# A change to a kernel

A Trainium2 kernel in Tile. Each change is traced through the code before it is run; then its result is given, and at the end why.

## The inputs

From the reference program:

~~~python
D_MODEL = 1024
BATCH = 1
SEQ = 512
DEPTH = 1
CTX_LEN = 256
GRID_W = 64
H_A = 8
DK_A = 128
DV_A = 128
W_A = H_A * DV_A
QKV_A = 2 * H_A * DK_A + W_A
CONV_W = 5
H_B = 4
DQK_B = 128
DV_B = 256
W_B = H_B * DV_B
CHUNK = 64
EPS = 1e-6
COL_NAMES = ('a_q', 'a_k', 'a_v', 'a_z', 'a_beta', 'a_alpha',
             'b_q', 'b_k', 'b_v', 'b_o', 'b_z', 'b_i', 'b_f',
             'g_a', 'g_b')
COL_SIZES = (H_A * DK_A, H_A * DK_A, W_A, W_A, 2 * H_A, 2 * H_A,
             H_B * DQK_B, H_B * DQK_B, W_B, W_B, W_B, 2 * H_B, 2 * H_B,
             D_MODEL, D_MODEL)
COL_OFFSETS = tuple(int(o) for o in np.cumsum(COL_SIZES)[:-1])
N_COLS = int(sum(COL_SIZES))
kernel_name = 'hybrid_deltanet_mlstm_prefix_dit'
_drawn_inputs = setup_inputs
def setup_inputs(seed: int = 0) -> dict:
    key = jax.random.key(seed)
    ks = jax.random.split(key, 20)
    f32 = jnp.float32
    def nrm(k, shape, s):
        return jax.random.normal(k, shape, f32) * s
    x = nrm(ks[0], (BATCH, SEQ, D_MODEL), 1.0)
    c = nrm(ks[1], (BATCH, D_MODEL), 1.0)
    ctx = nrm(ks[2], (BATCH, CTX_LEN, D_MODEL), 1.0)
    c_ctx = nrm(ks[3], (D_MODEL,), 1.0)
    ada_w = nrm(ks[4], (DEPTH, D_MODEL, 3 * D_MODEL), 0.5 * D_MODEL ** -0.5)
    ada_b = nrm(ks[5], (DEPTH, 3 * D_MODEL), 0.02)
    norm_g = 1.0 + nrm(ks[6], (DEPTH, D_MODEL), 0.02)
    w_in = nrm(ks[7], (DEPTH, D_MODEL, N_COLS), D_MODEL ** -0.5)
    conv_w = nrm(ks[8], (DEPTH, CONV_W, QKV_A), CONV_W ** -0.5)
    a_log = jnp.log(jax.random.uniform(ks[9], (DEPTH, 2, H_A), f32, 1.0, 16.0))
    dt = jnp.exp(jax.random.uniform(ks[10], (DEPTH, 2, H_A), f32,
                                    math.log(1e-3), math.log(1e-1)))
    dt_bias = dt + jnp.log(-jnp.expm1(-dt))
    norm_a_g = 1.0 + nrm(ks[11], (DEPTH, DV_A), 0.02)
    i_bias = nrm(ks[12], (DEPTH, 2, H_B), 0.1)
    f_bias = jnp.linspace(3.0, 6.0, H_B, dtype=f32) + nrm(ks[13], (DEPTH, 2, H_B), 0.1)
    norm_b_g = 1.0 + nrm(ks[14], (DEPTH, DV_B), 0.02)
    w_pa = nrm(ks[15], (DEPTH, W_A, D_MODEL), W_A ** -0.5)
    w_pb = nrm(ks[16], (DEPTH, W_B, D_MODEL), W_B ** -0.5)
    w_out = nrm(ks[17], (DEPTH, D_MODEL, D_MODEL), D_MODEL ** -0.5)
    final_g = 1.0 + nrm(ks[18], (D_MODEL,), 0.02)
    return {'x': x, 'c': c, 'ctx': ctx, 'c_ctx': c_ctx, 'ada_w': ada_w, 'ada_b': ada_b,
            'norm_g': norm_g, 'w_in': w_in, 'conv_w': conv_w, 'a_log': a_log,
            'dt_bias': dt_bias, 'norm_a_g': norm_a_g, 'i_bias': i_bias, 'f_bias': f_bias,
            'norm_b_g': norm_b_g, 'w_pa': w_pa, 'w_pb': w_pb, 'w_out': w_out,
            'final_g': final_g}
def setup_inputs(seed=0):
    import zlib
    import numpy as np
    out = dict(_drawn_inputs(seed))
    spreads = {}
    factors = {'c_ctx': 3.429,
     'ada_b': 4.939,
     'norm_g': 8.0,
     'a_log': 2.745,
     'norm_a_g': 25.98,
     'i_bias': 33.117,
     'norm_b_g': 41.47,
     'final_g': 8.394}
    for name, (base, spread) in spreads.items():
        noise = np.random.default_rng([zlib.crc32(name.encode()), seed]).standard_normal(out[name].shape)
        drawn = base * np.exp(spread * noise) if base else spread * noise
        out[name] = __import__('jax').numpy.asarray(drawn.astype(out[name].dtype))
    for name, factor in factors.items():
        out[name] = (out[name] * factor).astype(out[name].dtype)
    return out
~~~

## The kernel

This version passes the check below. Parts that the changes do not touch are left out, as marked.

~~~python
from contextlib import ExitStack
import concourse.bass as bass
import concourse.tile as tile
from concourse import mybir
from concourse.masks import make_identity
F32 = mybir.dt.float32
F32R = mybir.dt.float32r
AF = mybir.ActivationFunctionType
ALU = mybir.AluOpType
P = 128
D = 1024
KT = D // P
T = 512
TC = 256
TT = T + TC
NCH = TT // P
NCC = TC // P
NLC = T // P
GW = 64
GR = T // GW
HA = 8
HB = 4
DVB = 256
EPS = 1e-6
O_AQ, O_AK, O_AV, O_AZ, O_AB = 0, 1024, 2048, 3072, 4096
O_BQ, O_BK, O_BV, O_BO, O_BZ, O_BI = 4128, 4640, 5152, 6176, 7200, 8224
O_GA, O_GB = 8240, 9264
SEG = TC + 4
CW = TT + 4
def conv_col(ch):
    return ch * P if ch < NCC else SEG + (ch - NCC) * P
def hybrid(tc, x, c, ctx_in, c_ctx, ada_w, ada_b, norm_g, w_in, conv_w, a_log, dt_bias,
           norm_a_g, i_bias, f_bias, norm_b_g, w_pa, w_pb, w_out, final_g, out, dbg=None):
    nc = tc.nc
    es = ExitStack()
    const = es.enter_context(tc.tile_pool(name="const", bufs=1))
    hpool = es.enter_context(tc.tile_pool(name="hpool", bufs=1))
    wpool = es.enter_context(tc.tile_pool(name="wpool", bufs=2))
    dram = es.enter_context(tc.tile_pool(name="dram", bufs=1, space=bass.MemoryType.DRAM))
    ps_d = es.enter_context(tc.tile_pool(name="ps_d", bufs=3, space=bass.MemoryType.PSUM))
    ps_m = es.enter_context(tc.tile_pool(name="ps_m", bufs=4, space=bass.MemoryType.PSUM))
    ps_o = es.enter_context(tc.tile_pool(name="ps_o", bufs=1, space=bass.MemoryType.PSUM))
    def dump(name, t):
        if dbg and name in dbg:
            nc.sync.dma_start(dbg[name], t)
    def psd():
        return ps_d.tile([P, 512], F32, tag="d", name="psd")
    def psm():
        return ps_m.tile([P, 512], F32, tag="m", name="psm")
    def bc(ap, shape):
        return ap.broadcast_to(shape)
    def select(o, i, n, keep_ge):
        s = 1 if keep_ge else -1
        nc.gpsimd.affine_select(out=o, in_=i, pattern=[[0, n], [s, P]], compare_op=ALU.is_ge,
                                fill=0.0, base=0, channel_multiplier=-s)
    ident = const.tile([P, P], F32, name="ident")
    make_identity(nc, ident)
    ones = const.tile([P, P], F32, name="ones")
    nc.vector.memset(ones, 1.0)
    m_le = const.tile([P, P], F32, name="m_le")
    m_ge = const.tile([P, P], F32, name="m_ge")
    m_gt = const.tile([P, P], F32, name="m_gt")
    m_lt = const.tile([P, P], F32, name="m_lt")
    m_first = const.tile([P, P], F32, name="m_first")
    m_last = const.tile([P, P], F32, name="m_last")
    for m, st, base, cm, op in ((m_le, 1, 0, -1, ALU.is_ge), (m_ge, -1, 0, 1, ALU.is_ge),
                                (m_gt, -1, 0, 1, ALU.is_gt), (m_lt, 1, 0, -1, ALU.is_gt),
                                (m_first, 0, 0, 1, ALU.is_equal), (m_last, 0, 1 - P, 1, ALU.is_equal)):
        nc.gpsimd.affine_select(out=m, in_=ones, pattern=[[st, P]], compare_op=op, fill=0.0,
                                base=base, channel_multiplier=cm)
    neg1 = const.tile([P, P], F32, name="neg1")
    neg2 = const.tile([P, P], F32, name="neg2")
# ... lines 73 to 78 left out
    cpow = const.tile([P, 2], F32, name="cpow")
    nc.vector.memset(cpow[:, 0:1], -0.5)
    nc.vector.memset(cpow[:, 1:2], 0.5)
    hh = hpool.tile([P, KT, TT], F32R, name="hh")
    hl = hpool.tile([P, KT, TT], F32R, name="hl")
    xperm = x.rearrange("(r w) d -> w r d", w=GW)
    operm = out.rearrange("(r w) d -> w r d", w=GW)
    prm = const.tile([P, 51], F32, name="prm")
    cwt = const.tile([P, 120], F32, name="cwt")
    gbias = const.tile([P, 48], F32, name="gbias")
    alog = const.tile([P, 16], F32, name="alog")
    GS = const.tile([P, KT, 2], F32, name="GS")
    SH = const.tile([P, KT, 2], F32, name="SH")
    gate_row = const.tile([1, D], F32, name="gate_row")
    st = ExitStack()
    sp = st.enter_context(tc.tile_pool(name="start", bufs=1))
    prow = sp.tile([51, P], F32, name="prow")
    for r0, n, src in ((0, 24, ada_b[0].rearrange("(r p) -> r p", p=P)), (24, 8, norm_g[0].rearrange("(r p) -> r p", p=P)),
                       (32, 8, c[0].rearrange("(r p) -> r p", p=P)), (40, 8, c_ctx.rearrange("(r p) -> r p", p=P)),
                       (48, 1, norm_a_g), (49, 2, norm_b_g[0].rearrange("(r p) -> r p", p=P))):
        nc.sync.dma_start(prow[r0:r0 + n, :], src)
    xts = []
    xview = [xperm[16 * i:16 * i + 16] for i in range(NLC)] + [ctx_in[P * i:P * i + P, :] for i in range(NCC)]
    tok0 = [TC + P * i for i in range(NLC)] + [P * i for i in range(NCC)]
    for i in range(NCH):
        t = sp.tile([P, D], F32, name=f"xt{i}")
# ... lines 105 to 109 left out
    def load_ada(b):
        for k2 in range(4):
            t = wpool.tile([P, 2, 512], F32, tag="raw", name="ada_t", bufs=3)
            nc.sync.dma_start(t, adr[:, 2 * k2:2 * k2 + 2, b:b + 512])
            ada_t[b, k2] = t
    crow = sp.tile([120, P], F32, name="crow")
    nc.sync.dma_start(crow, conv_w[0].rearrange("k (r p) -> (k r) p", p=P))
    nc.vector.memset(gbias[:, 0:16], 0.0)
    for c0, n, src in ((16, 16, dt_bias), (32, 8, i_bias), (40, 8, f_bias)):
# ... lines 119 to 126 left out
    sc = sp.tile([P, KT, 2], F32, name="sc")
    nc.scalar.activation(sc, prm[:, 32:48].rearrange("p (s k) -> p k s", s=2), AF.Silu)
    norm_a = prm[:, 48:49]
    ss = sp.tile([P, NCH], F32, name="ss")
    rs = sp.tile([P, NCH], F32, name="rs")
    junk = sp.tile([P, D], F32, name="junk")
    xn = sp.tile([P, KT, TT], F32, name="xn")
    dg = []
    for i in range(NCH):
# ... lines 136 to 138 left out
        g = sp.tile([P, P], F32, name=f"dg{i}")
# ... lines 140 to 148 left out
    for bi, b in enumerate(ada_blocks):
        load_ada(b)
        pa = psd()
        for kt in range(KT):
            nc.tensor.matmul(pa[0:2, :], sc[:, kt, :], ada_t[b, kt // 2][:, kt % 2, :], start=kt == 0, stop=kt == KT - 1)
        row = sp.tile([2, 512], F32, tag="arow", name="arow", bufs=2)
# ... lines 155 to 166 left out
        else:
            g1 = sp.tile([P, 4, 2], F32, tag="g1", name="g1", bufs=2)
# ... lines 169 to 171 left out
            for kt in range(k0, k0 + 4):
                for s, t0, t1 in ((0, TC, TT), (1, 0, TC)):
                    xs = xn[:, kt, t0:t1]
                    nc.scalar.activation(hh[:, kt, t0:t1], xs, AF.Identity, bias=SH[:, kt, s:s + 1], scale=GS[:, kt, s:s + 1])
                    nc.vector.tensor_scalar(xs, xs, GS[:, kt, s:s + 1], SH[:, kt, s:s + 1], op0=ALU.mult, op1=ALU.add)
                    nc.vector.tensor_tensor(hl[:, kt, t0:t1], xs, hh[:, kt, t0:t1].bitcast(F32), op=ALU.subtract)
                dump(f"h{kt}", xn[:, kt, :])
    def load_w(src, c0, n=P):
        raw = wpool.tile([P, KT, n], F32, tag="raw", name="raw", bufs=3)
        nc.sync.dma_start(raw, src[:, c0:c0 + n].rearrange("(kt p) n -> p kt n", p=P))
        wh = wpool.tile([P, KT, n], F32R, tag="wh", name="wh")
        nc.scalar.copy(wh, raw)
        wl = wpool.tile([P, KT, n], F32R, tag="wl", name="wl")
        nc.vector.tensor_tensor(wl, raw, wh.bitcast(F32), op=ALU.subtract)
        return wh, wl
    win = w_in[0]
    def dense_ch(w, rh, rl, t0, t1):
        wh, wl = w
        ps = psd()
        o = ps[:, 0:t1 - t0]
        for kt in range(KT):
            nc.tensor.matmul(o, wh[:, kt, :], rh[:, kt, t0:t1], start=kt == 0, stop=False)
            nc.tensor.matmul(o, wh[:, kt, :], rl[:, kt, t0:t1], start=False, stop=False)
            nc.tensor.matmul(o, wl[:, kt, :], rh[:, kt, t0:t1], start=False, stop=kt == KT - 1)
        return o
    gcol = const.tile([P, NCH, 32], F32, name="gcol")
    EGC = const.tile([P, NCH, 16], F32, name="EGC")
    NEGC = const.tile([P, NCH, 16], F32, name="NEGC")
    EKD = const.tile([P, NCH, 16], F32, name="EKD")
    EGL = const.tile([P, NCH, 16], F32, name="EGL")
    KW = const.tile([P, NCH, 8], F32, name="KW")
    BB = const.tile([P, NCH, 8], F32, name="BB")
    EM = const.tile([P, NCH, 8], F32, name="EM")
    SCL = const.tile([P, NCH, 8], F32, name="SCL")
    rows_d = dram.tile([32, T], F32, name="rows_d")
    wg = sp.tile([P, KT, 48], F32, name="wg")
# ... lines 208 to 210 left out
    wg2 = sp.tile([P, KT, 96], F32R, name="wg2")
    nc.scalar.copy(wg2[:, :, 0:48], wg)
    nc.vector.tensor_tensor(wg2[:, :, 48:96], wg, wg2[:, :, 0:48].bitcast(F32), op=ALU.subtract)
    GT = sp.tile([P, NCH, 48], F32, name="GT")
    for half in range(2):
# ... lines 216 to 229 left out
    X = sp.tile([P, NCH, 24], F32, name="X")
    nc.vector.tensor_copy(X[:, :, 0:16], GT[:, :, 16:32])
    nc.vector.tensor_scalar(X[:, :, 16:24], GT[:, :, 40:48], -1.0, None, op0=ALU.mult)
    E = sp.tile([P, NCH, 24], F32, name="E")
    nc.vector.scalar_tensor_tensor(E, X, -1.0, X, op0=ALU.mult, op1=ALU.max)
    nc.scalar.activation(E, E, AF.Exp, scale=-1.0)
    S1 = sp.tile([P, NCH, 24], F32, name="S1")
    S2 = sp.tile([P, NCH, 24], F32, name="S2")
# ... lines 238 to 241 left out
    Q = sp.tile([P, NCH, 24], F32, name="Q")
# ... lines 243 to 247 left out
    SPX = sp.tile([P, NCH, 24], F32, name="SPX")
    nc.vector.scalar_tensor_tensor(SPX, Q, 2.0, X, op0=ALU.mult, op1=ALU.add)
    ea = sp.tile([P, 16], F32, name="ea")
    nc.scalar.activation(ea, alog, AF.Exp)
    nc.vector.tensor_scalar(ea, ea, -1.0, None, op0=ALU.mult)
    PKA = sp.tile([P, NCH, 96], F32, name="PKA")
    PKB = sp.tile([P, NCH, 96], F32, name="PKB")
    LF = sp.tile([P, NCH, 8], F32, name="LF")
# ... lines 256 to 264 left out
    RA = sp.tile([96, TT], F32, name="RA")
    RB = sp.tile([96, TT], F32, name="RB")
    MR = sp.tile([96, TT], F32, name="MR")
    nc.vector.memset(MR, 0.0)
    for pk, rr in ((PKA, RA), (PKB, RB)):
        for half in range(2):
# ... lines 271 to 281 left out
    MC = sp.tile([P, NCH, 8], F32, name="MC")
    for half in range(2):
# ... lines 284 to 287 left out
        sl = slice(3 * half, 3 * half + 3)
# ... lines 289 to 291 left out
    GG = sp.tile([P, 2, NCH, 8], F32, name="GG")
    L2 = sp.tile([P, 2, NCH, 4], F32, name="L2")
    M2 = sp.tile([P, 2, NCH, 4], F32, name="M2")
    for d in range(2):
        nc.vector.tensor_copy(GG[:, d], gcol[:, :, 8 * d:8 * d + 8])
        nc.vector.tensor_copy(L2[:, d], LF[:, :, 4 * d:4 * d + 4])
        nc.vector.tensor_copy(M2[:, d], MC[:, :, 4 * d:4 * d + 4])
    def v16(t):
        return t.rearrange("p c (d h) -> p d c h", d=2)
    def cums(masks, src, n):
        pt = psm()
        for d in range(2):
            nc.tensor.matmul(pt[:, n * d:n * d + n], masks[d], src[:, d].rearrange("p c h -> p (c h)"), start=d == 0, stop=d == 1)
        return pt[:, 0:2 * n].rearrange("p (d c h) -> p d c h", d=2, c=NCH)
# ... lines 306 to 313 left out
    mend = sp.tile([P, 2, NCH, 4], F32, name="mend")
    mprev = sp.tile([P, 2, NCH, 4], F32, name="mprev")
# ... lines 316 to 321 left out
    AA = sp.tile([P, 2, NCH, 4], F32, name="AA")
    INT = sp.tile([P, 2, NCH, 4], F32, name="INT")
    tmpk = sp.tile([P, 2, NCH, 4], F32, name="tmpk")
# ... lines 325 to 337 left out
    tmps = sp.tile([P, 2, NCH, 4], F32, name="tmps")
# ... lines 339 to 342 left out
    pk = sp.tile([P, NLC, 32], F32, name="pk")
# ... lines 344 to 350 left out
    rows = sp.tile([32, T], F32, name="rows")
# ... lines 352 to 356 left out
    ya_d = dram.tile([D, T], F32, name="ya_d")
    yb_d = dram.tile([D, T], F32, name="yb_d")
    ms = ExitStack()
    mx = ms.enter_context(tc.tile_pool(name="mx", bufs=1))
    def zeroed(name, shape):
        t = mx.tile(shape, F32, name=name)
        nc.gpsimd.memset(t, 0.0)
        return t
    NPAD = 2
    pads = [zeroed(f"pad{i}", [P, CW + 4]) for i in range(NPAD)]
    pad_n = [0]
    TCt = zeroed("TCt", [64, 32, 32])
    A1 = zeroed("A1", [P, NCH, P])
    B1 = zeroed("B1", [P, NCH, P])
    A2, B2 = A1, B1
    XFs = [[zeroed(f"XF{d}{i}", [P, NCH, P]) for d in range(2)] for i in range(1)]
    heads = {}
    def qkv(h):
        res = {}
        for ty, off in (("k", O_AK), ("v", O_AV), ("q", O_AQ)):
            w = load_w(win, off + P * h)
            pad = pads[pad_n[0] % NPAD]
            pad_n[0] += 1
            p0 = dense_ch(w, hh, hl, TC, TT)
            nc.scalar.copy(pad[:, SEG + 2:SEG + 2 + T].rearrange("p (r w) -> p r w", w=GW), p0.rearrange("p (w r) -> p r w", r=GR))
            if ty != "q":
                p1 = dense_ch(w, hh, hl, 0, TC)
                nc.scalar.copy(pad[:, 2:2 + TC], p1)
                a0, n = 0, CW
            else:
                a0, n = SEG, T
            ti = {"q": 0, "k": 8, "v": 16}[ty] + h
            acc = mx.tile([P, n], F32, tag="cv" + ty, name="cv" + ty, bufs=1 if ty == "v" else 2)
            nc.vector.tensor_scalar(acc, pad[:, a0:a0 + n], cwt[:, ti:ti + 1], None, op0=ALU.mult)
            for k in range(1, 5):
                nc.vector.scalar_tensor_tensor(acc, pad[:, a0 + k:a0 + k + n], cwt[:, 24 * k + ti:24 * k + ti + 1],
                                               acc, op0=ALU.mult, op1=ALU.add)
            nc.scalar.activation(acc, acc, AF.Silu)
            res[ty] = acc
            dump(f"{ty}{h}", acc)
        heads[h] = res
    def t2(name):
        return mx.tile([P, T], F32, tag="t2", name=name, bufs=5)
    def transposes(src, cols):
        pt = psm()
        for i, cl in enumerate(cols):
            nc.tensor.transpose(pt[:, P * i:P * i + P], src[:, cl:cl + P], ident)
        return pt
    LAT = [conv_col(ch) for ch in range(NCC, NCH)]
    CTXC = [conv_col(ch) for ch in range(NCC)]
    BATCH = ((0, 3), (3, 6))
    def dn_prep(h):
        r = heads[h]
        k, v, q = r["k"], r["v"], r["q"]
        KTm = mx.tile([P, NCH, P], F32, tag="KT", name="KTm", bufs=2)
        ssk = mx.tile([P, NCH], F32, tag="ssk", name="ssk", bufs=2)
        sjunk = mx.tile([P, P], F32, tag="junk", name="sjunk")
# ... lines 414 to 419 left out
        rk2 = mx.tile([P, NCH], F32, tag="rk2", name="rk2", bufs=2)
        nk = mx.tile([P, NCH], F32, tag="nk", name="nk", bufs=2)
# ... lines 422 to 424 left out
        C1 = mx.tile([P, 2, NCH], F32, tag="C1", name="C1", bufs=2)
        C1E = mx.tile([P, 2, NCH], F32, tag="C1E", name="C1E", bufs=2)
# ... lines 427 to 429 left out
        Vt = mx.tile([P, NCH, P], F32, tag="Vt", name="Vt", bufs=2)
        for b0, b1 in BATCH:
            pt = transposes(v, [conv_col(ch) for ch in range(b0, b1)])
            n = b1 - b0
            nc.vector.tensor_tensor(Vt[:, b0:b1, :], pt[:, 0:n * P].rearrange("p (c i) -> p c i", i=P),
                                    nk[:, b0:b1].unsqueeze(2).broadcast_to([P, n, P]), op=ALU.mult)
        Dm = mx.tile([P, NCH, P], F32, tag="Dm", name="Dm")
        GD = Dm
        PD = mx.tile([P, NLC, P], F32, tag="Pm1", name="PD")
        for b0, b1 in BATCH:
            n = b1 - b0
            mm = []
            for d in range(2):
                m = mx.tile([P, n, P], F32, tag="Mm", name="Mm", bufs=2)
# ... lines 444 to 460 left out
            for i, ch in enumerate(range(b0, b1)):
                cl = conv_col(ch)
                nc.tensor.matmul(pt[:, P * i:P * i + P], k[:, cl:cl + P], k[:, cl:cl + P], start=i == 0, stop=i == n - 1)
            nc.vector.tensor_tensor(GD[:, b0:b1, :].rearrange("p c i -> p (c i)"), pt[:, 0:n * P],
                                    Dm[:, b0:b1, :].rearrange("p c i -> p (c i)"), op=ALU.mult)
        for b in range(4):
            sl = slice(32 * b, 32 * b + 32)
            for d in range(2):
                nc.vector.tensor_tensor(TCt[32 * d:32 * d + 32, 6 * b:6 * b + 6, :], GD[sl, :, sl],
                                        C1[sl, d, :].unsqueeze(2).broadcast_to([32, NCH, 32]), op=ALU.mult)
        L = mx.tile([64, 32, 32], F32, tag="L", name="L")
        Y = mx.tile([64, 32, 32], F32, tag="Y", name="Y")
        nc.vector.transpose(L[0:32], TCt[0:32].rearrange("p l i -> p i l"))
        nc.vector.transpose(L[32:64].rearrange("p r c -> p c r"), TCt[32:64].rearrange("p l i -> p i l"))
        nc.gpsimd.memset(Y, 0.0)
        nc.gpsimd.memset(Y.rearrange("p a b -> p (a b)")[:, 0:1024:33], 1.0)
        tmp = mx.tile([64, 256], F32, tag="tmp", name="tmp")
        for s in range(31):
# ... lines 479 to 483 left out
        XN = mx.tile([64, 32, 32], F32, tag="L", name="XN")
        XV = TCt
        nc.vector.transpose(XN.rearrange("p l s -> p s l"), Y)
        nc.vector.transpose(XV.rearrange("p l s -> p s l"), Y.rearrange("p r c -> p c r"))
        Xf, Xb, XfT, XbT = XN[0:32], XV[32:64], XV[0:32], XN[32:64]
        def place(dst, src, b):
            sl = slice(32 * b, 32 * b + 32)
            nc.gpsimd.tensor_copy(dst[sl, :, sl], src[:, 6 * b:6 * b + 6, :])
        XF = XFs[0]
        for b in range(4):
            place(A1, XbT if b % 2 else XfT, b)
            place(B1, Xf if b % 2 else Xb, b)
        for i, j in ((1, 0), (2, 3)):
# ... lines 497 to 501 left out
        cm = mx.tile([P, 2, NCH], F32, tag="cm", name="cm", bufs=2)
# ... lines 503 to 510 left out
        W = mx.tile([P, NCH, P], F32, tag="W", name="W")
        def prods(lhs, rhs, b0, b1):
            pt = psm()
            for i, ch in enumerate(range(b0, b1)):
                nc.tensor.matmul(pt[:, P * i:P * i + P], lhs[:, ch, :], rhs[:, ch, :], start=i == 0, stop=ch == b1 - 1)
            return pt[:, 0:(b1 - b0) * P].rearrange("p (c i) -> p c i", i=P)
# ... lines 517 to 534 left out
        W2 = mx.tile([P, NCH, P], F32, tag="W", name="W2")
# ... lines 536 to 544 left out
        P0 = mx.tile([P, NLC, P], F32, tag="Pm0", name="P0")
        select(P0, PD, NLC, True)
        select(PD, PD, NLC, False)
        Pm, Qd = [P0, PD], []
        for d in range(2):
            eg = t2("eg")
            nc.sync.dma_start(eg, rows_d[8 * d + h].partition_broadcast(P))
            t = mx.tile([P, T], F32, tag=f"Qd{d}", name="Qd")
            nc.gpsimd.tensor_tensor(t, q, eg, op=ALU.mult)
            Qd.append(t)
        q2 = t2("q2")
        nc.gpsimd.tensor_tensor(q2, q, q, op=ALU.mult)
        pt = psm()
        for i in range(NLC):
            nc.tensor.matmul(pt[:, i:i + 1], q2[:, P * i:P * i + P], ones[:, 0:1], start=i == 0, stop=i == NLC - 1)
        ssq = mx.tile([P, NLC], F32, tag="ssq", name="ssq", bufs=2)
        nc.vector.tensor_scalar(ssq, pt[:, 0:NLC], EPS * P, EPS * EPS * P, op0=ALU.mult, op1=ALU.add)
        r.update(KT=KTm, Vt=Vt, C1=C1, C1E=C1E, XF=XF, Pm=Pm, Qd=Qd, ssq=ssq)
    ORDER = (list(range(NCH)), list(range(NCC))[::-1] + list(range(NCC, NCH))[::-1])
    def dn_scan(h):
        r = heads[h]
        k = r["k"]
        ops = ps_o.tile([P, 512], F32, tag="o", name="ops")
        S = [None, None]
        nmm = 0
        for s in range(NCH):
            for d in range(2):
                ch = ORDER[d][s]
                cl = conv_col(ch)
                g = 8 * d + h
                pt = psm()
                if s == 0:
                    R = r["Vt"][:, ch, :]
                else:
                    nc.tensor.matmul(pt[:, 0:P], k[:, cl:cl + P], S[d], start=True, stop=True)
                    R = mx.tile([P, P], F32, tag="R", name="R", bufs=3)
                    nc.vector.scalar_tensor_tensor(R, pt[:, 0:P], NEGC[:, ch, g:g + 1], r["Vt"][:, ch, :], op0=ALU.mult, op1=ALU.add)
                nc.tensor.matmul(pt[:, P:2 * P], r["XF"][d][:, ch, :], R, start=True, stop=True)
                if s < NCH - 1:
                    ud = mx.tile([P, P], F32, tag="ud", name="ud", bufs=3)
                    nc.scalar.activation(ud, pt[:, P:2 * P], AF.Copy, scale=r["C1E"][:, d, ch:ch + 1])
                if s >= NCC:
                    u = mx.tile([P, P], F32, tag="u", name="u", bufs=3)
                    nc.vector.tensor_scalar(u, pt[:, P:2 * P], r["C1"][:, d, ch:ch + 1], None, op0=ALU.mult)
                    cc = ch - NCC
                    o = ops[:, P * cc:P * cc + P]
                    nc.tensor.matmul(o, r["Qd"][d][:, P * cc:P * cc + P], S[d], start=nmm == 0, stop=False)
                    nmm += 2
                    nc.tensor.matmul(o, r["Pm"][d][:, cc, :], u, start=False, stop=nmm == 4 * NLC)
                if s < NCH - 1:
                    nc.tensor.matmul(pt[:, 2 * P:3 * P], r["KT"][:, ch, :], ud, start=True, stop=True)
                    Sn = mx.tile([P, P], F32, tag=f"S{d}", name="Sn", bufs=2)
                    if s == 0:
                        nc.scalar.copy(Sn, pt[:, 2 * P:3 * P])
                    else:
                        nc.vector.scalar_tensor_tensor(Sn, S[d], EGL[:, ch, g:g + 1], pt[:, 2 * P:3 * P], op0=ALU.mult, op1=ALU.add)
                    S[d] = Sn
        r["o"] = ops
    def dn_out(h):
        r = heads.pop(h)
        w = load_w(win, O_AZ + P * h)
        pz = dense_ch(w, hh, hl, TC, TT)
        sz = t2("sz")
        nc.scalar.activation(sz, pz, AF.Silu)
        ops = r["o"]
        so = mx.tile([P, NLC], F32, tag="so", name="so", bufs=2)
        on = t2("on").rearrange("p (c i) -> p c i", i=P)
        for i in range(NLC):
            nc.scalar.activation(on[:, i, :], ops[:, P * i:P * i + P], AF.Square, accum_out=so[:, i:i + 1])
        nc.vector.scalar_tensor_tensor(so, so, 1.0 / P, r["ssq"], op0=ALU.mult, op1=ALU.add)
        nc.gpsimd.tensor_tensor(so, so, cpow[:, 0:1].broadcast_to([P, NLC]), op=ALU.pow)
        nc.vector.tensor_tensor(on, ops.rearrange("p (c i) -> p c i", i=P), so.unsqueeze(2).broadcast_to([P, NLC, P]), op=ALU.mult)
        dump(f"on{h}", on)
        pt = psm()
        for i in range(NLC):
            nc.tensor.transpose(pt[:, P * i:P * i + P], on[:, i, :], ident)
        ya = t2("ya")
        nc.vector.scalar_tensor_tensor(ya.rearrange("p (w r) -> p w r", r=GR), pt.rearrange("p (r w) -> p w r", w=GW), norm_a,
                                       sz.rearrange("p (w r) -> p w r", r=GR), op0=ALU.mult, op1=ALU.mult)
        nc.sync.dma_start(ya_d[P * h:P * h + P, :], ya)
    ml = {}
    def ml_dense(j):
        w = load_w(win, O_BK + P * j)
        k = mx.tile([P, TT], F32, tag="mk", name="mk")
        sck = float(P) ** -0.5
        nc.scalar.activation(k[:, TC:TT], dense_ch(w, hh, hl, TC, TT), AF.Copy, scale=sck)
        nc.scalar.activation(k[:, 0:TC], dense_ch(w, hh, hl, 0, TC), AF.Copy, scale=sck)
        w = load_w(win, O_BQ + P * j)
        q = mx.tile([P, T], F32, tag="mq", name="mq")
        nc.scalar.copy(q, dense_ch(w, hh, hl, TC, TT))
        V = mx.tile([P, NCH, DVB + 4], F32, tag="mV", name="mV")
        nc.gpsimd.memset(V[:, :, DVB:DVB + 1], 1.0)
        for half in range(2):
            wh, wl = load_w(win, O_BV + DVB * j + P * half)
            for ch0 in (0, 3):
                ps = psd()
                n = 0
                for ch in range(ch0, ch0 + 3):
                    o = ps[:, P * (ch - ch0):P * (ch - ch0) + P]
                    tk = slice(P * ch, P * ch + P)
                    for kt in range(KT):
                        for a, b in ((hh, wh), (hh, wl), (hl, wh)):
                            nc.tensor.matmul(o, a[:, kt, tk], b[:, kt, :], start=n == 0, stop=n == 3 * 3 * KT - 1)
                            n += 1
                nc.scalar.copy(V[:, ch0:ch0 + 3, P * half:P * half + P], ps[:, 0:3 * P].rearrange("p (c i) -> p c i", i=P))
        ml[j] = (q, k, V)
    def ml_mix(j):
        q, k, V = ml[j]
        NV = DVB + 1
        kw = []
        for d in range(2):
            kw.append(mx.tile([P, NCH, P], F32, tag=f"kw{d}", name="kw"))
# ... lines 657 to 662 left out
        ps = psm()
# ... lines 664 to 666 left out
        for d in range(2):
# ... lines 668 to 674 left out
            t = mx.tile([P, T], F32, tag=f"wt{d}", name="wt")
# ... lines 676 to 679 left out
            t = mx.tile([P, T], F32, tag=f"Qs{d}", name="Qs")
            nc.gpsimd.tensor_tensor(t, q, ib, op=ALU.mult)
            Qs.append(t)
        H = mx.tile([P, NLC, DVB], F32, tag="H", name="H")
        C = [None, None]
        for s in range(NCH):
            for d in range(2):
                ch = ORDER[d][s]
                g = 4 * d + j
                if s >= NCC:
# ... lines 690 to 693 left out
                    den = mx.tile([P, 2], F32, tag="den", name="den", bufs=3)
# ... lines 695 to 698 left out
                    if s < NCC + NLC // 2:
                        nc.scalar.activation(H[:, cc, :], pn[:, 0:DVB], AF.Copy, scale=den[:, 1:2])
                    else:
                        nc.vector.scalar_tensor_tensor(H[:, cc, :], pn[:, 0:DVB], den[:, 1:2], H[:, cc, :], op0=ALU.mult, op1=ALU.add)
                if s < NCH - 1:
                    pc = psm()
                    nc.tensor.matmul(pc[:, 0:NV], kw[d][:, ch, :], V[:, ch, 0:NV], start=True, stop=True)
                    Cn = mx.tile([P, DVB + 4], F32, tag=f"C{d}", name="Cn", bufs=2)
                    if s == 0:
                        nc.scalar.copy(Cn[:, 0:NV], pc[:, 0:NV])
                    else:
                        nc.vector.scalar_tensor_tensor(Cn[:, 0:NV], C[d][:, 0:NV], SCL[:, ch, g:g + 1], pc[:, 0:NV], op0=ALU.mult, op1=ALU.add)
                    C[d] = Cn
        ml[j] = H
    def ml_out(j):
        H = ml.pop(j)
        dump(f"H{j}", H)
        sh = mx.tile([P, NLC], F32, tag="sh", name="sh", bufs=2)
        hj = mx.tile([P, DVB], F32, tag="junk", name="hj")
        for i in range(NLC):
            nc.scalar.activation(hj, H[:, i, :], AF.Square, accum_out=sh[:, i:i + 1])
        nc.vector.tensor_scalar(sh, sh, 1.0 / DVB, EPS, op0=ALU.mult, op1=ALU.add)
        nc.gpsimd.tensor_tensor(sh, sh, cpow[:, 0:1].broadcast_to([P, NLC]), op=ALU.pow)
        nc.vector.tensor_tensor(H, H, sh.unsqueeze(2).broadcast_to([P, NLC, DVB]), op=ALU.mult)
        for half in range(2):
            w = load_w(win, O_BO + DVB * j + P * half)
            og = t2("og")
            nc.scalar.activation(og, dense_ch(w, hh, hl, TC, TT), AF.Sigmoid)
            w = load_w(win, O_BZ + DVB * j + P * half)
            zz = t2("zz")
            nc.scalar.activation(zz, dense_ch(w, hh, hl, TC, TT), AF.Silu)
            nc.gpsimd.tensor_tensor(og, og, zz, op=ALU.mult)
            pt = psm()
            for i in range(NLC):
                nc.tensor.transpose(pt[:, P * i:P * i + P], H[:, i, P * half:P * half + P], ident)
            yb = t2("yb")
            nc.vector.scalar_tensor_tensor(yb, pt, prm[:, 49 + half:50 + half], og, op0=ALU.mult, op1=ALU.mult)
            r0 = DVB * j + P * half
            nc.sync.dma_start(yb_d[r0:r0 + P, :], yb)
    qkv(0)
    for h in range(HA):
        dn_prep(h)
        dn_scan(h)
        dn_out(h)
        if h % 2 == 0:
            ml_dense(h // 2)
        else:
            ml_mix(h // 2)
            ml_out(h // 2)
        if h + 1 < HA:
            qkv(h + 1)
    ms.close()
    my = es.enter_context(tc.tile_pool(name="my", bufs=1))
    yh = my.tile([P, KT, T], F32R, name="yh")
    yl = my.tile([P, KT, T], F32R, name="yl")
    mgs = ExitStack()
    mg = mgs.enter_context(tc.tile_pool(name="mg", bufs=1))
    parts = []
    for name, src in (("a", ya_d), ("b", yb_d)):
        ph = mg.tile([P, KT, T], F32R, name=f"y{name}h")
        pl = mg.tile([P, KT, T], F32R, name=f"y{name}l")
        for kt in range(KT):
            t = mg.tile([P, T], F32, tag="yld", name="yld", bufs=2)
            nc.sync.dma_start(t, src[P * kt:P * kt + P, :])
            nc.scalar.copy(ph[:, kt, :], t)
            nc.vector.tensor_tensor(pl[:, kt, :], t, ph[:, kt, :].bitcast(F32), op=ALU.subtract)
        parts.append((ph, pl))
    for n in range(KT):
        terms = []
        for (ph, pl), wsrc, goff in ((parts[0], w_pa[0], O_GA), (parts[1], w_pb[0], O_GB)):
            w = load_w(win, goff + P * n)
            g = mg.tile([P, T], F32, tag="sg", name="sg", bufs=2)
            nc.scalar.activation(g, dense_ch(w, hh, hl, TC, TT), AF.Sigmoid)
            w = load_w(wsrc, P * n)
            t = mg.tile([P, T], F32, tag="yt", name="yt", bufs=2)
            nc.vector.tensor_tensor(t, dense_ch(w, ph, pl, 0, T), g, op=ALU.mult)
            terms.append(t)
        nc.gpsimd.tensor_tensor(terms[0], terms[0], terms[1], op=ALU.add)
        nc.scalar.copy(yh[:, n, :], terms[0])
        nc.vector.tensor_tensor(yl[:, n, :], terms[0], yh[:, n, :].bitcast(F32), op=ALU.subtract)
    mgs.close()
    mg = es.enter_context(tc.tile_pool(name="mo", bufs=1))
    gbc = mg.tile([P, D], F32, name="gbc")
    fbc = mg.tile([P, D], F32, name="fbc")
    abr = mg.tile([1, D], F32, name="abr")
    nc.sync.dma_start(abr, ada_b[:, 2 * D:3 * D])
    nc.vector.tensor_tensor(abr, abr, gate_row, op=ALU.add)
    g_d = dram.tile([1, D], F32, name="g_d")
    nc.sync.dma_start(g_d, abr)
    nc.sync.dma_start(gbc, g_d[0].partition_broadcast(P))
    nc.sync.dma_start(fbc, final_g.partition_broadcast(P))
    xr = [mg.tile([P, D], F32, tag="xr", name="xr", bufs=4) for i in range(NLC)]
    for i in range(NLC):
        nc.sync.dma_start(xr[i], xview[i])
    sf = mg.tile([P, NLC], F32, name="sf")
    NO = 8
    for n in range(NO):
        wh, wl = load_w(w_out[0], P * n)
        ps = psd()
        m = 0
        for i in range(NLC):
            for kt in range(KT):
                for a, b in ((yh, wh), (yh, wl), (yl, wh)):
                    nc.tensor.matmul(ps[:, P * i:P * i + P], a[:, kt, P * i:P * i + P], b[:, kt, :], start=m == 0, stop=m == NLC * KT * 3 - 1)
                    m += 1
        for i in range(NLC):
            cs = slice(P * n, P * n + P)
            t = mg.tile([P, P], F32, tag="ot", name="ot", bufs=3)
            nc.vector.tensor_tensor(t, ps[:, P * i:P * i + P], gbc[:, cs], op=ALU.mult)
            nc.vector.tensor_tensor(xr[i][:, cs], xr[i][:, cs], t, op=ALU.add)
    for i in range(NLC):
        oj = mg.tile([P, D], F32, tag="oj", name="oj", bufs=2)
        nc.scalar.activation(oj, xr[i], AF.Square, accum_out=sf[:, i:i + 1])
        nc.vector.tensor_scalar(sf[:, i:i + 1], sf[:, i:i + 1], 1.0 / D, EPS, op0=ALU.mult, op1=ALU.add)
        nc.gpsimd.tensor_tensor(sf[:, i:i + 1], sf[:, i:i + 1], cpow[:, 0:1], op=ALU.pow)
        nc.vector.scalar_tensor_tensor(oj, xr[i], sf[:, i:i + 1], fbc, op0=ALU.mult, op1=ALU.mult)
        nc.sync.dma_start(operm[16 * i:16 * i + 16], oj)
    es.close()
_INS = ['x', 'c', 'ctx', 'c_ctx', 'ada_w', 'ada_b', 'norm_g', 'w_in', 'conv_w', 'a_log', 'dt_bias',
        'norm_a_g', 'i_bias', 'f_bias', 'norm_b_g', 'w_pa', 'w_pb', 'w_out', 'final_g']
def kernel(**inputs):
# ... lines 820 to 824 left out
    for name in _INS:
        a = np.ascontiguousarray(inputs[name])
        arrays[f"in_{name}"] = a
        ap = nc.dram_tensor(f"in_{name}", a.shape, mybir.dt.from_np(a.dtype), kind="ExternalInput").ap()
        aps.append(ap[0] if name in ('x', 'ctx') else ap)
    o = nc.dram_tensor("out_0", (T, D), F32, kind="ExternalOutput").ap()
# ... lines 831 to 835 left out
~~~

## The check

Each version is built for the chip and then run in the instruction-level simulator with its race detector on. The run must end, and the outputs must be finite and agree with the reference within bounds. A version can fail by a data race, a semaphore race, a deadlock, NaN or inf, wrong values, a read of memory that it has not written, or a refusal by the build. The simulator fills memory that was never written with NaN and refuses most reads of bytes that still belong to an earlier tile. Tile gives a tile its slot at its first write; tiles of one tag take their slots in the order in which the code first writes them, while other ready work may be reordered; a deadlock over slots is found when the kernel is built.

## Change 1, to the kernel above

~~~diff
--- before.py
+++ after.py
@@ -34,12 +34,13 @@
     nc = tc.nc
     es = ExitStack()
     const = es.enter_context(tc.tile_pool(name="const", bufs=1))
-    hpool = es.enter_context(tc.tile_pool(name="hpool", bufs=1))
     wpool = es.enter_context(tc.tile_pool(name="wpool", bufs=2))
     dram = es.enter_context(tc.tile_pool(name="dram", bufs=1, space=bass.MemoryType.DRAM))
     ps_d = es.enter_context(tc.tile_pool(name="ps_d", bufs=3, space=bass.MemoryType.PSUM))
     ps_m = es.enter_context(tc.tile_pool(name="ps_m", bufs=4, space=bass.MemoryType.PSUM))
     ps_o = es.enter_context(tc.tile_pool(name="ps_o", bufs=1, space=bass.MemoryType.PSUM))
+    hs = ExitStack()
+    hpool = hs.enter_context(tc.tile_pool(name="hpool", bufs=1))
     def dump(name, t):
         if dbg and name in dbg:
             nc.sync.dma_start(dbg[name], t)
@@ -53,20 +54,24 @@
         s = 1 if keep_ge else -1
         nc.gpsimd.affine_select(out=o, in_=i, pattern=[[0, n], [s, P]], compare_op=ALU.is_ge,
                                 fill=0.0, base=0, channel_multiplier=-s)
+    hh = hpool.tile([P, KT, TT], F32R, name="hh")
+    hl = hpool.tile([P, KT, TT], F32R, name="hl")
     ident = const.tile([P, P], F32, name="ident")
     make_identity(nc, ident)
     ones = const.tile([P, P], F32, name="ones")
     nc.vector.memset(ones, 1.0)
-    m_le = const.tile([P, P], F32, name="m_le")
-    m_ge = const.tile([P, P], F32, name="m_ge")
+    st = ExitStack()
+    sp = st.enter_context(tc.tile_pool(name="start", bufs=1))
+    m_le = sp.tile([P, P], F32, name="m_le")
+    m_ge = sp.tile([P, P], F32, name="m_ge")
     m_gt = const.tile([P, P], F32, name="m_gt")
     m_lt = const.tile([P, P], F32, name="m_lt")
-    m_first = const.tile([P, P], F32, name="m_first")
-    m_last = const.tile([P, P], F32, name="m_last")
-    for m, st, base, cm, op in ((m_le, 1, 0, -1, ALU.is_ge), (m_ge, -1, 0, 1, ALU.is_ge),
+    m_first = sp.tile([P, P], F32, name="m_first")
+    m_last = sp.tile([P, P], F32, name="m_last")
+    for m, inc, base, cm, op in ((m_le, 1, 0, -1, ALU.is_ge), (m_ge, -1, 0, 1, ALU.is_ge),
                                 (m_gt, -1, 0, 1, ALU.is_gt), (m_lt, 1, 0, -1, ALU.is_gt),
                                 (m_first, 0, 0, 1, ALU.is_equal), (m_last, 0, 1 - P, 1, ALU.is_equal)):
-        nc.gpsimd.affine_select(out=m, in_=ones, pattern=[[st, P]], compare_op=op, fill=0.0,
+        nc.gpsimd.affine_select(out=m, in_=ones, pattern=[[inc, P]], compare_op=op, fill=0.0,
                                 base=base, channel_multiplier=cm)
     neg1 = const.tile([P, P], F32, name="neg1")
     neg2 = const.tile([P, P], F32, name="neg2")
@@ -79,8 +84,6 @@
     cpow = const.tile([P, 2], F32, name="cpow")
     nc.vector.memset(cpow[:, 0:1], -0.5)
     nc.vector.memset(cpow[:, 1:2], 0.5)
-    hh = hpool.tile([P, KT, TT], F32R, name="hh")
-    hl = hpool.tile([P, KT, TT], F32R, name="hl")
     xperm = x.rearrange("(r w) d -> w r d", w=GW)
     operm = out.rearrange("(r w) d -> w r d", w=GW)
     prm = const.tile([P, 51], F32, name="prm")
@@ -90,8 +93,6 @@
     GS = const.tile([P, KT, 2], F32, name="GS")
     SH = const.tile([P, KT, 2], F32, name="SH")
     gate_row = const.tile([1, D], F32, name="gate_row")
-    st = ExitStack()
-    sp = st.enter_context(tc.tile_pool(name="start", bufs=1))
     prow = sp.tile([51, P], F32, name="prow")
     for r0, n, src in ((0, 24, ada_b[0].rearrange("(r p) -> r p", p=P)), (24, 8, norm_g[0].rearrange("(r p) -> r p", p=P)),
                        (32, 8, c[0].rearrange("(r p) -> r p", p=P)), (40, 8, c_ctx.rearrange("(r p) -> r p", p=P)),
@@ -176,14 +177,19 @@
                     nc.vector.tensor_scalar(xs, xs, GS[:, kt, s:s + 1], SH[:, kt, s:s + 1], op0=ALU.mult, op1=ALU.add)
                     nc.vector.tensor_tensor(hl[:, kt, t0:t1], xs, hh[:, kt, t0:t1].bitcast(F32), op=ALU.subtract)
                 dump(f"h{kt}", xn[:, kt, :])
-    def load_w(src, c0, n=P):
-        raw = wpool.tile([P, KT, n], F32, tag="raw", name="raw", bufs=3)
-        nc.sync.dma_start(raw, src[:, c0:c0 + n].rearrange("(kt p) n -> p kt n", p=P))
-        wh = wpool.tile([P, KT, n], F32R, tag="wh", name="wh")
+    whs = wpool.tile([P, 2, KT, P], F32R, name="whs", bufs=1)
+    wls = wpool.tile([P, 2, KT, P], F32R, name="wls", bufs=1)
+    slot = [0]
+    def split_w(src, c0, wh, wl):
+        raw = wpool.tile([P, KT, P], F32, tag="raw", name="raw", bufs=3)
+        nc.sync.dma_start(raw, src[:, c0:c0 + P].rearrange("(kt p) n -> p kt n", p=P))
         nc.scalar.copy(wh, raw)
-        wl = wpool.tile([P, KT, n], F32R, tag="wl", name="wl")
         nc.vector.tensor_tensor(wl, raw, wh.bitcast(F32), op=ALU.subtract)
-        return wh, wl
+    def load_w(src, c0, at=None):
+        i = slot[0] % 2 if at is None else at
+        slot[0] = i + 1
+        split_w(src, c0, whs[:, i], wls[:, i])
+        return whs[:, i], wls[:, i]
     win = w_in[0]
     def dense_ch(w, rh, rl, t0, t1):
         wh, wl = w
@@ -365,7 +371,8 @@
     NPAD = 2
     pads = [zeroed(f"pad{i}", [P, CW + 4]) for i in range(NPAD)]
     pad_n = [0]
-    TCt = zeroed("TCt", [64, 32, 32])
+    TL = zeroed("TL", [P, 32, 32])
+    TCt, L = TL[64:128], TL[0:64]
     A1 = zeroed("A1", [P, NCH, P])
     B1 = zeroed("B1", [P, NCH, P])
     A2, B2 = A1, B1
@@ -386,7 +393,7 @@
             else:
                 a0, n = SEG, T
             ti = {"q": 0, "k": 8, "v": 16}[ty] + h
-            acc = mx.tile([P, n], F32, tag="cv" + ty, name="cv" + ty, bufs=1 if ty == "v" else 2)
+            acc = mx.tile([P, n], F32, tag="cv" + ty, name="cv" + ty, bufs=2 if ty == "v" else 3)
             nc.vector.tensor_scalar(acc, pad[:, a0:a0 + n], cwt[:, ti:ti + 1], None, op0=ALU.mult)
             for k in range(1, 5):
                 nc.vector.scalar_tensor_tensor(acc, pad[:, a0 + k:a0 + k + n], cwt[:, 24 * k + ti:24 * k + ti + 1],
@@ -405,7 +412,7 @@
     LAT = [conv_col(ch) for ch in range(NCC, NCH)]
     CTXC = [conv_col(ch) for ch in range(NCC)]
     BATCH = ((0, 3), (3, 6))
-    def dn_prep(h):
+    def dn_prepa(h):
         r = heads[h]
         k, v, q = r["k"], r["v"], r["q"]
         KTm = mx.tile([P, NCH, P], F32, tag="KT", name="KTm", bufs=2)
@@ -433,9 +440,9 @@
             n = b1 - b0
             nc.vector.tensor_tensor(Vt[:, b0:b1, :], pt[:, 0:n * P].rearrange("p (c i) -> p c i", i=P),
                                     nk[:, b0:b1].unsqueeze(2).broadcast_to([P, n, P]), op=ALU.mult)
-        Dm = mx.tile([P, NCH, P], F32, tag="Dm", name="Dm")
+        Dm = mx.tile([P, NCH, P], F32, tag="Dm", name="Dm", bufs=2)
         GD = Dm
-        PD = mx.tile([P, NLC, P], F32, tag="Pm1", name="PD")
+        PD = mx.tile([P, NLC, P], F32, tag="Pm1", name="PD", bufs=2)
         for b0, b1 in BATCH:
             n = b1 - b0
             mm = []
@@ -466,12 +473,11 @@
         for b in range(4):
             sl = slice(32 * b, 32 * b + 32)
             for d in range(2):
-                nc.vector.tensor_tensor(TCt[32 * d:32 * d + 32, 6 * b:6 * b + 6, :], GD[sl, :, sl],
+                nc.vector.tensor_tensor(TL[64 + 32 * d:96 + 32 * d, 6 * b:6 * b + 6, :], GD[sl, :, sl],
                                         C1[sl, d, :].unsqueeze(2).broadcast_to([32, NCH, 32]), op=ALU.mult)
-        L = mx.tile([64, 32, 32], F32, tag="L", name="L")
         Y = mx.tile([64, 32, 32], F32, tag="Y", name="Y")
-        nc.vector.transpose(L[0:32], TCt[0:32].rearrange("p l i -> p i l"))
-        nc.vector.transpose(L[32:64].rearrange("p r c -> p c r"), TCt[32:64].rearrange("p l i -> p i l"))
+        nc.vector.transpose(L[0:32], TL[64:96].rearrange("p l i -> p i l"))
+        nc.vector.transpose(L[32:64].rearrange("p r c -> p c r"), TL[96:128].rearrange("p l i -> p i l"))
         nc.gpsimd.memset(Y, 0.0)
         nc.gpsimd.memset(Y.rearrange("p a b -> p (a b)")[:, 0:1024:33], 1.0)
         tmp = mx.tile([64, 256], F32, tag="tmp", name="tmp")
@@ -481,11 +487,14 @@
             nc.vector.tensor_tensor(tv, L[:, s + 1:32, s:s + 1].broadcast_to([64, m, w]),
                                     Y[:, s:s + 1, 0:w].broadcast_to([64, m, w]), op=ALU.mult)
             nc.vector.tensor_tensor(Y[:, s + 1:32, 0:w], Y[:, s + 1:32, 0:w], tv, op=ALU.subtract)
-        XN = mx.tile([64, 32, 32], F32, tag="L", name="XN")
-        XV = TCt
+        XN, XV = L, TCt
         nc.vector.transpose(XN.rearrange("p l s -> p s l"), Y)
         nc.vector.transpose(XV.rearrange("p l s -> p s l"), Y.rearrange("p r c -> p c r"))
-        Xf, Xb, XfT, XbT = XN[0:32], XV[32:64], XV[0:32], XN[32:64]
+        r.update(k=k, q=q, KT=KTm, Vt=Vt, C1=C1, C1E=C1E, GD=GD, PD=PD)
+    def dn_prepb(h):
+        r = heads[h]
+        k, q, C1, GD, PD = r["k"], r["q"], r["C1"], r["GD"], r["PD"]
+        Xf, Xb, XfT, XbT = TL[0:32], TL[96:128], TL[64:96], TL[32:64]
         def place(dst, src, b):
             sl = slice(32 * b, 32 * b + 32)
             nc.gpsimd.tensor_copy(dst[sl, :, sl], src[:, 6 * b:6 * b + 6, :])
@@ -559,7 +568,7 @@
             nc.tensor.matmul(pt[:, i:i + 1], q2[:, P * i:P * i + P], ones[:, 0:1], start=i == 0, stop=i == NLC - 1)
         ssq = mx.tile([P, NLC], F32, tag="ssq", name="ssq", bufs=2)
         nc.vector.tensor_scalar(ssq, pt[:, 0:NLC], EPS * P, EPS * EPS * P, op0=ALU.mult, op1=ALU.add)
-        r.update(KT=KTm, Vt=Vt, C1=C1, C1E=C1E, XF=XF, Pm=Pm, Qd=Qd, ssq=ssq)
+        r.update(XF=XF, Pm=Pm, Qd=Qd, ssq=ssq)
     ORDER = (list(range(NCH)), list(range(NCC))[::-1] + list(range(NCC, NCH))[::-1])
     def dn_scan(h):
         r = heads[h]
@@ -600,12 +609,15 @@
                         nc.vector.scalar_tensor_tensor(Sn, S[d], EGL[:, ch, g:g + 1], pt[:, 2 * P:3 * P], op0=ALU.mult, op1=ALU.add)
                     S[d] = Sn
         r["o"] = ops
-    def dn_out(h):
-        r = heads.pop(h)
+    def z_dense(h):
         w = load_w(win, O_AZ + P * h)
         pz = dense_ch(w, hh, hl, TC, TT)
         sz = t2("sz")
         nc.scalar.activation(sz, pz, AF.Silu)
+        heads[h]["sz"] = sz
+    def dn_out(h):
+        r = heads.pop(h)
+        sz = r["sz"]
         ops = r["o"]
         so = mx.tile([P, NLC], F32, tag="so", name="so", bufs=2)
         on = t2("on").rearrange("p (c i) -> p c i", i=P)
@@ -635,18 +647,18 @@
         V = mx.tile([P, NCH, DVB + 4], F32, tag="mV", name="mV")
         nc.gpsimd.memset(V[:, :, DVB:DVB + 1], 1.0)
         for half in range(2):
-            wh, wl = load_w(win, O_BV + DVB * j + P * half)
-            for ch0 in (0, 3):
-                ps = psd()
-                n = 0
-                for ch in range(ch0, ch0 + 3):
-                    o = ps[:, P * (ch - ch0):P * (ch - ch0) + P]
-                    tk = slice(P * ch, P * ch + P)
-                    for kt in range(KT):
-                        for a, b in ((hh, wh), (hh, wl), (hl, wh)):
-                            nc.tensor.matmul(o, a[:, kt, tk], b[:, kt, :], start=n == 0, stop=n == 3 * 3 * KT - 1)
-                            n += 1
-                nc.scalar.copy(V[:, ch0:ch0 + 3, P * half:P * half + P], ps[:, 0:3 * P].rearrange("p (c i) -> p c i", i=P))
+            load_w(win, O_BV + DVB * j + P * half, at=half)
+        for ch0 in range(0, NCH, 2):
+            ps = psd()
+            n = 0
+            for ch in range(ch0, ch0 + 2):
+                o = ps[:, DVB * (ch - ch0):DVB * (ch - ch0) + DVB]
+                tk = slice(P * ch, P * ch + P)
+                for kt in range(KT):
+                    for a, b in ((hh, whs), (hh, wls), (hl, whs)):
+                        nc.tensor.matmul(o, a[:, kt, tk], b[:, :, kt, :], start=n == 0, stop=n == 2 * 3 * KT - 1)
+                        n += 1
+            nc.scalar.copy(V[:, ch0:ch0 + 2, 0:DVB], ps.rearrange("p (c i) -> p c i", i=DVB))
         ml[j] = (q, k, V)
     def ml_mix(j):
         q, k, V = ml[j]
@@ -703,7 +715,7 @@
                 if s < NCH - 1:
                     pc = psm()
                     nc.tensor.matmul(pc[:, 0:NV], kw[d][:, ch, :], V[:, ch, 0:NV], start=True, stop=True)
-                    Cn = mx.tile([P, DVB + 4], F32, tag=f"C{d}", name="Cn", bufs=2)
+                    Cn = mx.tile([P, DVB + 4], F32, tag=f"mC{d}", name="Cn", bufs=2)
                     if s == 0:
                         nc.scalar.copy(Cn[:, 0:NV], pc[:, 0:NV])
                     else:
@@ -735,22 +747,45 @@
             nc.vector.scalar_tensor_tensor(yb, pt, prm[:, 49 + half:50 + half], og, op0=ALU.mult, op1=ALU.mult)
             r0 = DVB * j + P * half
             nc.sync.dma_start(yb_d[r0:r0 + P, :], yb)
+    sg_d = dram.tile([2 * KT, P, T], F32, name="sg_d")
+    def g_dense(n):
+        w = load_w(win, O_GA + P * n)
+        t = t2("sg")
+        nc.scalar.activation(t, dense_ch(w, hh, hl, TC, TT), AF.Sigmoid)
+        nc.sync.dma_start(sg_d[n], t)
+    gn = [0]
+    def g_some(n):
+        for _ in range(n):
+            if gn[0] < 2 * KT:
+                g_dense(gn[0])
+                gn[0] += 1
     qkv(0)
+    qkv(1)
+    dn_prepa(0)
     for h in range(HA):
-        dn_prep(h)
+        z_dense(h)
+        dn_prepb(h)
         dn_scan(h)
+        if h + 1 < HA:
+            dn_prepa(h + 1)
         dn_out(h)
+        if h + 2 < HA:
+            qkv(h + 2)
+        else:
+            g_some(4)
         if h % 2 == 0:
             ml_dense(h // 2)
         else:
             ml_mix(h // 2)
             ml_out(h // 2)
-        if h + 1 < HA:
-            qkv(h + 1)
+    g_some(2 * KT)
     ms.close()
+    hs.close()
     my = es.enter_context(tc.tile_pool(name="my", bufs=1))
     yh = my.tile([P, KT, T], F32R, name="yh")
     yl = my.tile([P, KT, T], F32R, name="yl")
+    HD = D // 2
+    wo = [(my.tile([P, KT, HD], F32R, name="woh"), my.tile([P, KT, HD], F32R, name="wol"))]
     mgs = ExitStack()
     mg = mgs.enter_context(tc.tile_pool(name="mg", bufs=1))
     parts = []
@@ -758,17 +793,16 @@
         ph = mg.tile([P, KT, T], F32R, name=f"y{name}h")
         pl = mg.tile([P, KT, T], F32R, name=f"y{name}l")
         for kt in range(KT):
-            t = mg.tile([P, T], F32, tag="yld", name="yld", bufs=2)
+            t = mg.tile([P, T], F32, tag="yld", name="yld", bufs=3)
             nc.sync.dma_start(t, src[P * kt:P * kt + P, :])
             nc.scalar.copy(ph[:, kt, :], t)
             nc.vector.tensor_tensor(pl[:, kt, :], t, ph[:, kt, :].bitcast(F32), op=ALU.subtract)
         parts.append((ph, pl))
     for n in range(KT):
         terms = []
-        for (ph, pl), wsrc, goff in ((parts[0], w_pa[0], O_GA), (parts[1], w_pb[0], O_GB)):
-            w = load_w(win, goff + P * n)
+        for i, ((ph, pl), wsrc) in enumerate(((parts[0], w_pa[0]), (parts[1], w_pb[0]))):
             g = mg.tile([P, T], F32, tag="sg", name="sg", bufs=2)
-            nc.scalar.activation(g, dense_ch(w, hh, hl, TC, TT), AF.Sigmoid)
+            nc.sync.dma_start(g, sg_d[KT * i + n])
             w = load_w(wsrc, P * n)
             t = mg.tile([P, T], F32, tag="yt", name="yt", bufs=2)
             nc.vector.tensor_tensor(t, dense_ch(w, ph, pl, 0, T), g, op=ALU.mult)
@@ -776,6 +810,11 @@
         nc.gpsimd.tensor_tensor(terms[0], terms[0], terms[1], op=ALU.add)
         nc.scalar.copy(yh[:, n, :], terms[0])
         nc.vector.tensor_tensor(yl[:, n, :], terms[0], yh[:, n, :].bitcast(F32), op=ALU.subtract)
+    def load_wo(half):
+        for n in range(HD // P):
+            cs = slice(P * n, P * n + P)
+            split_w(w_out[0], HD * half + P * n, wo[half][0][:, :, cs], wo[half][1][:, :, cs])
+    load_wo(0)
     mgs.close()
     mg = es.enter_context(tc.tile_pool(name="mo", bufs=1))
     gbc = mg.tile([P, D], F32, name="gbc")
@@ -791,20 +830,20 @@
     for i in range(NLC):
         nc.sync.dma_start(xr[i], xview[i])
     sf = mg.tile([P, NLC], F32, name="sf")
-    NO = 8
-    for n in range(NO):
-        wh, wl = load_w(w_out[0], P * n)
-        ps = psd()
-        m = 0
+    wo.append((mg.tile([P, KT, HD], F32R, name="woh1"), mg.tile([P, KT, HD], F32R, name="wol1")))
+    load_wo(1)
+    for half in range(2):
+        wh, wl = wo[half]
+        cs = slice(HD * half, HD * half + HD)
         for i in range(NLC):
+            ps = psd()
+            m = 0
             for kt in range(KT):
                 for a, b in ((yh, wh), (yh, wl), (yl, wh)):
-                    nc.tensor.matmul(ps[:, P * i:P * i + P], a[:, kt, P * i:P * i + P], b[:, kt, :], start=m == 0, stop=m == NLC * KT * 3 - 1)
+                    nc.tensor.matmul(ps, a[:, kt, P * i:P * i + P], b[:, kt, :], start=m == 0, stop=m == KT * 3 - 1)
                     m += 1
-        for i in range(NLC):
-            cs = slice(P * n, P * n + P)
-            t = mg.tile([P, P], F32, tag="ot", name="ot", bufs=3)
-            nc.vector.tensor_tensor(t, ps[:, P * i:P * i + P], gbc[:, cs], op=ALU.mult)
+            t = mg.tile([P, HD], F32, tag="ot", name="ot", bufs=2)
+            nc.vector.tensor_tensor(t, ps, gbc[:, cs], op=ALU.mult)
             nc.vector.tensor_tensor(xr[i][:, cs], xr[i][:, cs], t, op=ALU.add)
     for i in range(NLC):
         oj = mg.tile([P, D], F32, tag="oj", name="oj", bufs=2)
~~~

### Trace

1. The hunks in order.
- `hpool` moves to a new stack `hs`, opened after the PSUM pools. `hh` and `hl` are created earlier.
- `st`/`sp` open before the masks; `m_le`, `m_ge`, `m_first`, `m_last` move to `start`; loop variable `st` becomes `inc`.
- `load_w` writes halves of the fixed tiles `whs`/`wls` through `split_w`; counter `slot`.
- `TCt` and `L` become the halves of `TL` [128,32,32].
- Tags `cvq`/`cvk` get 3 buffers, `cvv` 2, `Dm` and `Pm1` 2.
- `dn_prep` is split into `dn_prepa`/`dn_prepb`; `z_dense` leaves `dn_out`.
- The `ml_dense` V product uses N=256; tag `C{d}` becomes `mC{d}`.
- Gates are computed early into DRAM `sg_d`; the main loop is pipelined; `hs.close()` is added.
- The output projection uses N=512 with `wo` halves.

2. Does the mask loop clobber the stack? The variable is now `inc`, in both the tuple target and `pattern=[[inc, P]]`, so `st` stays an ExitStack. Each mask is written by the same `affine_select`. `m_le`/`m_ge` are fit for the start phase (`cums`), but a later use would read a closed pool. The lines filling `Mm` in `dn_prepa` and parts of `ml_mix` are left out, so this is not settled; no printed line after the start phase names the moved masks.

3. Pool nesting: es(const..ps_o), hs(hpool), st(start), then ms(mx). The close of `st` is among left-out lines, as before. At the end come `ms.close()`, `hs.close()`, then `my` opens. Is `hh` read after that? The remaining dense calls are `dense_ch(w, ph, pl, 0, T)` and the output loop reads `yh`, `yl`, `wo`. No read of `hh`/`hl` remains.

4. Weight halves. qkv(0): k takes i=0, v i=1, q i=0 (slot 2, then 2%2=0). The third load rewrites half 0, which the k matmuls read; the tile is the same, so Tile orders write after read. Every `w` is consumed before two further loads. `ml_dense`: `at=0`, `at=1`, then slot=2, so the next load takes half 0. No printed caller passes `n`. Bytes: 2 × 8192, against 4 × 4096 before.

5. V product. ch0 = 0, 2, 4. `o` is columns 0:256, then 256:512, exactly one 2 KiB bank. `start=n == 0` occurs once; the Trainium skill's PSUM page says it clears the bits of the whole bank in the quadrants written, so columns 256:512 overwrite at n=24 and accumulate afterwards. Stop is at 2·3·8−1=47, the last of 48. The moving operand `b[:, :, kt, :]` is [P,2,128], stride 1024, against `o` [P,256]: 256 elements on each side, in half-major order, matching V columns 0:128 and 128:256. The printed lines do not show the builder demanding equal ranks; a small doubt stays. The copy takes [P,2,256] into `V[:, ch0:ch0+2, 0:DVB]`; column 256 keeps its 1.0.

6. `TL`. Old `Xf=XN[0:32]`, `Xb=XV[32:64]`, `XfT=XV[0:32]`, `XbT=XN[32:64]`. With XN=TL[0:64] and XV=TL[64:128] these are TL[0:32], TL[96:128], TL[64:96], TL[32:64], as written. The writes go to 64+32d, so d=0 gives 64:96 and d=1 gives 96:128; the transposes read those same ranges. Starts are 0, 32, 64, 96; the 64-row operands start at 0 or 64. The solve reads `L` and `Y`, both from partition 0, so its two SBUF inputs share a start quadrant. `GD[sl]` and `C1[sl]` share one too. Lanes 24:32 are zero first; later they hold the identity, whose diagonal the solve (`s+1:32, s`) never reads. `TL` is fully memset.

7. Does `TL` survive from prepa(h+1) to prepb(h+1)? Between them come dn_out(h), qkv or g_some, ml_* and z_dense(h+1); none names it. prepa(h+1) rewrites it after prepb(h)'s `place` reads, in the same tile, hence ordered. Does prepb have its names? It fetches k, q, C1, GD, PD, and takes `XF`, A1, B1 from outside; the printed lines use no other local of `dn_prepa`. The left-out lines of that half cannot be checked.

8. Loop trips. Before the loop: qkv(0), qkv(1), prepa(0). h=0: z(0), prepb(0), scan(0), prepa(1), out(0), qkv(2). h=5 issues qkv(7). h=6: prepa(7), then g_some(4). h=7: no prepa, g_some(4). The final call does the last 8, for 16 gates. n=8 gives 8240+1024=9264=O_GB. Reads `sg_d[KT * i + n]` cover 0..15 after their writes to the same DRAM tile.

9. Slots. At qkv(3), k3 needs k0's slot, last read in scan(0): free. v2 follows v0's last read in prepa(0). KT, Vt, C1, C1E, Dm, PD have two slots, and prepa(h+1) follows scan(h). Pm0, Qd, XF and ssq are written in prepb, after the previous scan. `ops` has one bank: out(h) precedes scan(h+1).

10. Tag `t2`, 5 slots, is the suspicion: `sz` is held from z_dense(h) to the final product of dn_out(h). The order is sz, eg, eg, q2, (any in prepa), on, ya. If slots strictly rotated, `ya` could demand `sz`'s slot while reading it. Tile takes slots from a free pool, and both `eg` and `q2` are dead after `Qd` and `ssq`. So `on` and `ya` find room beside `sz`, and no cycle forms on the printed lines.

11. SBUF in the mx phase, 32-byte rounding. const 11,360 + wpool 28,672 + hpool 49,152 = 89,184. mx: pads 6,208; TL 4,096; A1/B1 6,144; XF 6,144; cv 6,144+9,312+6,208; t2 10,240; KT and Vt 12,288; Dm 6,144; Pm1 4,096; Mm 3,072; Y 4,096; tmp 1,024; W 3,072; Pm0 2,048; Qd 4,096; R/ud/u 4,608; S 2,048; mk/mq/mV 11,360; kw 6,144; wt/Qs 8,192; H 4,096; mC 4,224; junk 1,024; small 864: 136,992. The total is 226,176, about 7.3 KB more than before.

12. The skill's SBUF page gives 229,376 active and about 212,992 after descriptor scratch. The old version, about 218.9 KB by the same count, already exceeds the lower figure yet builds, so that reserve cannot apply in full here. The new total is 3,200 bytes under 229,376. The exact limit is set where lines are left out; this stays the main risk.

13. Tail. Merge phase: 40,032 + my 65,536 + mg 79,872 = 185,440. The `mo` phase is smaller. `wo[0]` lives in `my`, so it survives `mgs.close()`; `wo[1]` is written by `load_wo(1)` before half=1 reads it. Each `psd()` takes one full bank, start m=0, stop m=23 of 24. Columns `cs` 0:512 and 512:1024 cover D.

14. Tag `C1` formerly joined a statistic and the state `Cn`; `mC1` separates them, harmless.

15. Weighing: no printed line yields a race, a stale read or a wrong index. The riskiest new access is the long-held `sz` in `t2`, closed by free-pool slots; space and unseen names leave a residue towards a build refusal. A pass is forecast.

Verdict before the run: it passes the check (chance of passing: 80 in 100).

### Result

The version passed the check.

## Why change 1 passed

A near version deadlocked:

~~~text
DeadlockException: Deadlock detected!
Tile mV_3749 (needed by I-3750, InstMemset from kernel.py::648) is waiting for a slot of tag 'mV' (without tag= or offset=, a tile's tag is its name) of pool 'mx' (bufs=1); all of that tag's slots are held by mV_1944.
Tile Mm_3385 (needed by I-3386, InstTensorScalarAffineSelect from kernel.py::55) is waiting for a slot of tag 'Mm' (without tag= or offset=, a tile's tag is its name) of pool 'mx' (bufs=2); all of that tag's slots are held by Mm_3369, Mm_3371.
Tile Cn_2789 (needed by I-2790, InstTensorScalarPtr from kernel.py::722) is waiting for a slot of tag 'C1' of pool 'mx' (bufs=2); all of that tag's slots are held by C1_2416, Cn_2781.
[cut]
~~~

From that version to this one:

~~~diff
--- before.py
+++ after.py
@@ -716,5 +716,5 @@
                     pc = psm()
                     nc.tensor.matmul(pc[:, 0:NV], kw[d][:, ch, :], V[:, ch, 0:NV], start=True, stop=True)
-                    Cn = mx.tile([P, DVB + 4], F32, tag=f"C{d}", name="Cn", bufs=2)
+                    Cn = mx.tile([P, DVB + 4], F32, tag=f"mC{d}", name="Cn", bufs=2)
                     if s == 0:
                         nc.scalar.copy(Cn[:, 0:NV], pc[:, 0:NV])
~~~

In the printed code the tag is where this version could most easily have broken. `dn_prepa` puts its `C1` under `tag="C1"`, bufs=2. In `ml_mix` the near version's `tag=f"C{d}"` gives that same tag for d=1.

The new order calls `dn_prepa(h + 1)` before `ml_mix(h // 2)`. The first case is h=1: head 2's `C1` is written, and `dn_prepb(2)` and `dn_scan(2)` still have to read it. The s=0 state takes the other slot. At s=1, `scalar_tensor_tensor(Cn[:, 0:NV], C[d][:, 0:NV], ...)` writes a new state while reading the old one, so three slots are needed.

The message says it: `Cn_2789` waits on tag 'C1', held by `C1_2416` and `Cn_2781`, likely head 2's statistic and the s=0 state. Scan 2 cannot free `C1_2416` first, since its `psm()` tiles share tag "m" with the later `pc` tiles of `ml_mix` and come after them in code order. The `mV` and `Mm` waits are likely consequences.

`tag=f"mC{d}"` gives the states two slots of their own. The rule comes from the message and the stated slot order. In the starting kernel `dn_prep(h+1)` came after `ml_mix`, when the previous `C1` was dead.

On a chip. No chip run of this version is shown, and a pass in the simulator leaves that open.

The trace in hindsight. The forecast was right. The decisive place is step 14, which saw that `C1` "formerly joined a statistic and the state `Cn`" but closed it as "harmless", without counting that the new call order needs three slots of two. Step 9 counted `C1` against `dn_prepa` and the scan only, not against `ml_mix`. So the pass was reached without its main reason. The recounts agree: 226,176 bytes, 3,200 under 229,376, growth 7,360, stop 47, 16 gates, 185,440 in the merge phase. The pass settles the space doubt of step 12, the operand ranks of step 5, and the left-out readers of the moved masks and names in steps 2 and 7. Steps 2, 7 and 12 rested partly on left-out lines.

To carry over. When a change moves a tile's first write ahead of another stage, expand every computed tag such as `f"C{d}"` and count the live tiles of each tag across that stage, including the old and new state that one instruction holds together.
